# A change to a kernel

A Trainium2 kernel in raw Bass. Each change is traced through the code before it is run; then its result is given, and at the end why.

## The inputs

From the reference program:

~~~python
D_MODEL = 1024
BATCH = 1
SEQ = 256
DEPTH = 2
N_META = 16
EPS = 1e-6
HY_WIDTH = D_MODEL
HY_ORDER = 2
HY_SHORT = 3
HY_BANDS = 16
HY_EMB = 2 * HY_BANDS + 1
HY_FILTER_HIDDEN = 64
HY_DECAY_PCT_SHORT = 0.3
HY_DECAY_PCT_LONG = 1.5
HY_DECAY_TARGET = 1e-2
HY_FILTER_OUT_SCALE = 0.02
LRU_WIDTH = D_MODEL
LRU_BLOCKS = 8
LRU_BLOCK = LRU_WIDTH // LRU_BLOCKS
LRU_CONV = 4
LRU_C = 8.0
LRU_A_MIN = 0.9
LRU_A_MAX = 0.999
RET_HEADS = 4
RET_DK = D_MODEL // RET_HEADS
RET_DV = D_MODEL // RET_HEADS
RET_WIDTH = RET_HEADS * RET_DV
RET_CHUNK = 128
ROPE_BASE = 10000.0
N_BRANCH = 3
BRANCH_WIDTH = D_MODEL
D_FF = ((8 * D_MODEL + 3 * 256 - 1) // (3 * 256)) * 256
OFF_LRU_X = HY_ORDER * HY_WIDTH + HY_WIDTH
OFF_LRU_G = OFF_LRU_X + LRU_WIDTH
OFF_Q = OFF_LRU_G + LRU_WIDTH
OFF_K = OFF_Q + RET_HEADS * RET_DK
OFF_V = OFF_K + RET_HEADS * RET_DK
OFF_G = OFF_V + RET_WIDTH
OFF_MERGE = OFF_G + RET_WIDTH
D_IN = OFF_MERGE + N_BRANCH * D_MODEL
~~~

The reference program's inputs, by name, type and shape:

~~~text
x: float32 [1, 256, 1024]
meta_tokens: float32 [16, 1024]
norm1_g: float32 [2, 1024]
w_in: float32 [2, 1024, 12288]
hy_conv_w: float32 [2, 3, 3072]
hy_conv_b: float32 [2, 3072]
hy_f_w1: float32 [2, 33, 64]
hy_f_b1: float32 [2, 64]
hy_f_w2: float32 [2, 64, 64]
hy_f_b2: float32 [2, 64]
hy_f_w3: float32 [2, 64, 64]
hy_f_b3: float32 [2, 64]
hy_f_freq: float32 [2, 64]
hy_f_wout: float32 [2, 64, 4096]
hy_skip: float32 [2, 2, 1024]
lru_conv_w: float32 [2, 4, 1024]
lru_conv_b: float32 [2, 1024]
lru_gate_w: float32 [2, 2, 2, 8, 128, 128]
lru_gate_b: float32 [2, 2, 2, 1024]
lru_lambda: float32 [2, 2, 1024]
w_branch: float32 [2, 3, 1024, 1024]
w_out: float32 [2, 1024, 1024]
norm2_g: float32 [2, 1024]
ffn_w_gu: float32 [2, 1024, 5632]
ffn_w_down: float32 [2, 2816, 1024]
final_g: float32 [1024]
~~~

## The kernel

This version passes the check below. Parts that the changes do not touch are left out, as marked.

~~~python
from contextlib import ExitStack
import numpy as np
import concourse.bass as bass
from concourse import mybir
P = 128
DEPTH = 2
D_MODEL = 1024
SEQ = 256
N_META = 16
T = SEQ + N_META
EPS = 1e-6
KC = D_MODEL // P
HEADS = 4
D_FF = 2816
FT = D_FF // P
HID = 64
EMB = 33
BANDS = 16
CHUNKS = [(0, 96), (96, 96), (192, 80)]
CM = 96
REM = T - 2 * P
TAIL = 32
ROWS = (P, P, 3 * TAIL)
N_PAT = 3
FW = 2 * 2 * P + N_PAT * P
NF = 512
HALF = 4
RAW = 5
SPL = 4
BANKS = 7
SG = 6
F32 = mybir.dt.float32
F32R = mybir.dt.float32r
ALU = mybir.AluOpType
ACT = mybir.ActivationFunctionType
C_N1, C_N2 = 0, 8
C_HW, C_HB = 16, 88
C_SKIP = 112
C_LW, C_LB = 128, 160
C_GB = 168
C_LAM = 200
N_PAR = 216
C_W1, C_W2, C_W3 = 0, 64, 128
C_B1, C_B2, C_B3, C_FR, C_SGN = 256, 257, 258, 259, 260
N_FIL = 261
def schedule():
    hy = lambda *js: [("hy", j) for j in js]
    lx = lambda *js: [("lx", j) for j in js]
    lg = lambda *js: [("lg", j) for j in js]
    s = [("u", 0)] + hy(16, 17, 18, 19) + [("H",)] + hy(20, 21, 22) + [("Fs", 0, 0)] + hy(23, 0) + [("FK", 0, 0), ("T", 0, 0)] + hy(1, 2) + [("W", 0, 0)] + hy(3) + [("c8",)] + hy(4)
    s += [("I", 0, 0), ("Fs", 0, 1)] + hy(5, 6) + [("FK", 0, 1), ("T", 0, 1)] + hy(7, 8) + [("W", 0, 1)] + hy(9, 10)
    s += [("I", 0, 1), ("Fs", 1, 0)] + hy(11, 12) + [("FK", 1, 0), ("T", 1, 0)] + hy(13, 14) + [("W", 1, 0)]
    s += hy(15) + lx(0, 1) + [("I", 1, 0), ("Fs", 1, 1)] + lx(2, 3) + [("FK", 1, 1), ("T", 1, 1)] + lx(4, 5)
    s += [("W", 1, 1)] + lx(6, 7) + lg(0) + [("I", 1, 1)] + lg(1, 2, 3, 4) + [("LX", 0)] + lg(5, 6) + [("G", 0)] + lg(7)
    m = [(k, 0, j) for j in range(8) for k in ("mg", "mp")] + [("mg", 1, j) for j in range(6)]
    lru = lambda f: [("La", f), 1, ("Lb", f), 2, ("Lc", f), 2, ("Ld", f), 1, ("Le", f), 1, ("Lf", f), 1, ("Lg", f)]
    chain = lru(0) + [("LX", 1), 2, ("G", 1), 1] + lru(1) + [3]
    for c in chain:
        if isinstance(c, tuple):
            s += [c]
# ... lines 61 to 64 left out
        s += [("mp", 1, j)]
        if j + 6 < 8:
            s += [("mg", 1, j + 6)]
    s += [("rq", 0), ("rv", 0), ("qlo", 0), ("rk", 0), ("rg", 0), ("klo", 0)]
    for h in range(HEADS):
        last = h == HEADS - 1
        s += [("RT", h), ("RS", h)]
        s += [("mg", 2, 0), ("mg", 2, 1)] if last else [("rv", h + 1)]
        s += [("RP", h)]
        s += [("mg", 2, 2)] if last else [("rq", h + 1)]
        s += [("RM", h)]
        s += [("mg", 2, 3)] if last else [("qlo", h + 1), ("rk", h + 1)]
        s += [("RV", h)]
        s += [("mg", 2, 4), ("mg", 2, 5)] if last else [("klo", h + 1), ("rg", h + 1)]
    s += [("mp", 2, 0), ("mp", 2, 1), ("mg", 2, 6), ("mg", 2, 7), ("mp", 2, 2), ("ms", 0), ("mp", 2, 3), ("mp", 2, 4),
          ("ms", 1), ("mp", 2, 5), ("mp", 2, 6), ("ms", 2), ("mp", 2, 7), ("ms", 3)]
    for k, n in (("wo", 0), ("dn", 1)):
# ... lines 82 to 115 left out
SPECTRA = [(0, 0), (0, 1), (1, 0), (1, 1), (2, 0)]
def item_jobs(it):
# ... lines 118 to 129 left out
        return [(it, 2)]
    if k in ("RT", "RS"):
        return [((k, it[1], c), 1) for c in range(3)]
    if k in ("u", "La", "Lb", "Lc", "Ld", "Le", "Lf", "Lg", "LX", "qlo", "klo", "ms", "nq", "nf", "c8",
             "H"):
        return []
    return [(it, 1)]
# ... lines 137 to 139 left out
        self.slabs, self.first_slab = [], {}
        self.bank, self.nth = {}, {}
        self.jobs = []
        self.before = {}
# ... lines 144 to 146 left out
        for it in self.items:
# ... lines 148 to 175 left out
    def place(self, it):
        return self.order[it[0]].index(it) + 1
    def jplace(self, job):
        return self.order[("job", job[0])].index(job) + 1
PLAN = Plan()
N_SLAB = len(PLAN.slabs)
NEXT = -(-N_SLAB // (RAW * SPL)) * RAW * SPL
SPLITS = [*range(SPL, N_SLAB), *range(NEXT, NEXT + SPL)]
TOGETHER = {("hy", 16): [("hy", 17), ("hy", 18)],
            ("fg", 0): [("fu", 0), ("fg", 1)]}
U = KC * T * 4
class Signals:
    def __init__(self, sem):
# ... lines 189 to 221 left out
        self.lru_tanh = sem("lru_tanh")
        self.lru_ab = sem("lru_ab")
        self.lru_ix = sem("lru_ix")
        self.lru_th = sem("lru_th")
        self.lru_sq = sem("lru_sq")
        self.lru_b = sem("lru_b")
        self.lru_scan = sem("lru_scan")
        self.lru_sum = sem("lru_sum")
        self.lru_y = sem("lru_y")
        self.l_hi = sem("l_hi")
        self.l_lo = sem("l_lo")
# ... lines 233 to 260 left out
        self.c8_done = sem("c8_done")
# ... lines 262 to 264 left out
def build(nc, h0, slabs, params, filt, wout, fin_g, cfwd, cinv, cfwd_s, cinv_s, rope, decay, window, zfeat, ident_in, out):
    plan = PLAN
    sems = []
    with ExitStack() as ctx:
        def sem(name):
            s = ctx.enter_context(nc.semaphore(name))
            sems.append(s)
            return s
        top = [(nc.sbuf_base + 31) // 32 * 32]
        def at(name, shape, offset, dt=F32):
            size = 4 * int(np.prod(shape[1:]))
            assert offset + size <= nc.sbuf_usable_end, (name, offset, size)
            return nc.alloc_sbuf_tensor_at(name, shape, dt, offset=offset)
        def sb(name, shape, dt=F32):
            t = at(name, shape, top[0], dt)
            top[0] += (4 * int(np.prod(shape[1:])) + 31) // 32 * 32
            return t
# ... lines 282 to 285 left out
        raw = at("raw", [P, RAW, KC * P], top[0] - 4 * RAW * KC * P)
        wh = sb("wh", [P, SPL, KC * P], F32R)
        warm = sb("warm", [P, 1])
        fwd_h = sb("fwd_h", [P, 2, FW], F32R)
        fwd_l = sb("fwd_l", [P, 2, FW], F32R)
        fwd_s = sb("fwd_s", [3 * TAIL, FW], F32R)
        inv_h = sb("inv_h", [P, 2, 2, T], F32R)
        inv_l = sb("inv_l", [P, 2, 2, T], F32R)
        inv_s = sb("inv_s", [P, T], F32R)
        inv_sl = sb("inv_sl", [P // 2, T], F32R)
        cs = sb("cs", [P, 2, T])
        ones = sb("ones", [P, P])
        ident = sb("ident", [P, P])
        zf = sb("zf", [EMB, T])
        par = sb("par", [P, N_PAR])
        fil = sb("fil", [P, N_FIL])
        c8 = sb("c8", [P, 2, 2 * KC])
# ... lines 303 to 305 left out
        ms = sb("ms", [P, T])
# ... lines 307 to 338 left out
        gl = at("gl", [P, KC, T], oL)
        lh = at("lh", [P, KC, T], oE, F32R)
        ll = at("ll", [P, KC, T], oE + U, F32R)
        lth = at("lth", [P, 2, HALF, T], oC)
        lr = at("lr", [P, 2, HALF, T], oD)
        li = at("li", [P, 2, HALF, T], oG)
        la2 = at("la2", [P, 2, HALF, T], U0)
# ... lines 346 to 351 left out
        rv = at("rv", [P, 2, T], o + 8704)
# ... lines 353 to 364 left out
        raw_fwd, raw_inv = at("raw_fwd", [P, 2, FW], oA), at("raw_inv", [P, 2, 2, T], oA + 8 * FW)
        raw_fs, raw_is = at("raw_fs", [3 * TAIL, FW], oA + 32768), at("raw_is", [P, T], oA + 32768 + 4 * FW)
        ps = ctx.enter_context(nc.psum_tensor("ps", [P, BANKS + 1, 512], F32))
# ... lines 368 to 372 left out
        S = Signals(sem)
        def made(job):
            b, n = plan.nth[job]
            return full[b], n
# ... lines 377 to 391 left out
        def rope_place(it):
            return [i for i in plan.items if i[0] in ("rq", "rk")].index(it) + 1
        def slab_used(n):
            if n < plan.first_down:
                job = plan.slab_job[n]
                return (S.pair_slab, job) if isinstance(job, int) else made(job)
            m = n - plan.first_down + 1
            if (8 * m) % FT == 0:
                return made(("dn", 8 * m // FT - 1))
            return down_slab, m - m // 11
        def split_count(n):
            return SPLITS.index(n) + 1
        def last_in_slot(n, slots):
            m = n - slots
            while m >= N_SLAB:
                m -= slots
            return m if m >= 0 else None
        def hy_dst(j):
            return (x1, x2, z)[j // KC][:, j % KC]
        def bank(job, m=P, n=T):
            return ps[0:m, plan.bank[job], 0:n]
        def pair(job):
            b = plan.bank[job]
            return ps[:, b:b + 2, 0:T]
        def load_params(eng, layer):
            return eng.dma_start(par[:], params[bass.ds(layer, 1)].rearrange("a p n -> p (a n)"))
        def load_fil(eng, layer):
            return eng.dma_start(fil[:], filt[bass.ds(layer, 1)].rearrange("a p n -> p (a n)"))
        def load_window(eng, f):
            return eng.dma_start(win[:], window[:, :, f * NF:(f + 1) * NF])
        def load_wout(eng, k):
            return eng.dma_start(wo_t[:], wout[bass.ds(k, 1)].rearrange("a p n -> p (a n)"))
        TWO_PI = 2 * np.pi
        PI_A = 6.28125
        PI_B = float(np.float32(TWO_PI - PI_A))
        PI_C = float(TWO_PI - PI_A - PI_B)
        PI_LE = 3.1415925
        MAGIC = 1.5 * 2.0 ** 23
        def mlp_argument(i, src, link):
            m = HID if i < 2 else P
            a, b, t = marg[0:m, 0], marg[0:m, 1], marg[0:m, 2]
            col = (C_B1, C_B2, C_B3)[i]
            link(nc.vector.tensor_scalar(t, src, fil[0:m, col:col + 1], fil[0:m, C_FR:C_FR + 1], ALU.add, ALU.mult))
            link(nc.vector.tensor_scalar(b, t, 1 / TWO_PI, MAGIC, ALU.mult, ALU.add))
            link(nc.vector.tensor_scalar(b, b, MAGIC, None, ALU.subtract))
            for p_ in (PI_A, PI_B, PI_C):
                link(nc.vector.scalar_tensor_tensor(out=t, in0=b, scalar=-p_, in1=t, op0=ALU.mult, op1=ALU.add))
            return nc.vector.tensor_scalar(a, t, PI_LE, -PI_LE, ALU.min, ALU.max)
        def mlp_sine(i):
            dst = (mact[0:HID, 0], mact[0:HID, 1], hdn_s[:])[i]
            return nc.scalar.activation(dst, marg[0:HID, 0] if i < 2 else marg[:, 0], ACT.Sin)
        def mlp_product(i, dst):
            w = (fil[0:EMB, C_W1:C_W1 + HID], fil[0:HID, C_W2:C_W2 + HID], fil[0:HID, C_W3:C_W3 + P])[i]
            return nc.tensor.matmul(dst[0:HID if i < 2 else P, 0:T], w, mact[0:HID, i - 1] if i else zf[:],
                                    start=True, stop=True)
        def features(link):
            link(nc.vector.memset(hdn_s[HID:P, 0:1], 0.0))
            return nc.vector.tensor_scalar(hdn_d[:], hdn_s[:], fil[:, C_SGN:C_SGN + 1], None, ALU.mult)
        c_h, c_net, c_slab, c_mat, c_rest = sem("c_h"), sem("c_net"), sem("c_slab"), sem("c_mat"), sem("c_rest")
        c_ones, c_sq, c_ms, c_rec, c_rstd = sem("c_ones"), sem("c_sq"), sem("c_ms"), sem("c_rec"), sem("c_rstd")
        c_mlp, c_arg, c_sin, c_feat, c_step = sem("c_mlp"), sem("c_arg"), sem("c_sin"), sem("c_feat"), sem("c_step")
        c_wh, c_wl, c_hi, c_lo = sem("c_wh"), sem("c_wl"), sem("c_hi"), sem("c_lo")
        with nc.Block() as block:
            @block.sync
            def _(sp):
                sp.dma_start(h[:, 0:4], h0[:, 0:4]).then_inc(c_h, 16)
                sp.dma_start(h[:, 4:8], h0[:, 4:8]).then_inc(c_h, 16)
                sp.dma_start(zf[:], zfeat).then_inc(c_net, 16)
                load_fil(sp, 0).then_inc(c_net, 16)
                for n in range(SPL):
                    sp.dma_start(raw[:, n], slabs[n]).then_inc(c_slab, 16)
                sp.dma_start(raw_fwd[:], cfwd).then_inc(c_mat, 16)
                sp.dma_start(raw_inv[:], cinv).then_inc(c_mat, 16)
                sp.dma_start(raw_fs[:], cfwd_s).then_inc(c_mat, 16)
                sp.dma_start(raw_is[:], cinv_s).then_inc(c_mat, 16)
                load_params(sp, 0).then_inc(c_rest, 16)
                load_window(sp, 0).then_inc(c_rest, 16)
                load_wout(sp, 0).then_inc(c_rest, 16)
                sp.dma_start(cs[:], rope).then_inc(c_rest, 16)
                sp.dma_start(ident[:], ident_in).then_inc(c_rest, 16)
                sp.dma_start(finp[:], fin_g).then_inc(c_rest, 16)
                sp.wait_ge(c_rest, 16 * 6)
            @block.scalar
            def _(act):
                act.wait_ge(c_h, 32)
                for j in range(KC):
                    nc.scalar.activation(utmp[:, j], h[:, j], ACT.Square).then_inc(c_sq, 1)
                for i in range(3):
                    act.wait_ge(c_arg, i + 1)
                    mlp_sine(i).then_inc(c_sin, 1)
                act.wait_ge(c_rec, 1)
                nc.scalar.activation(rstd[:], ms[:], ACT.Sqrt).then_inc(c_rstd, 1)
                act.wait_ge(c_slab, 16 * SPL)
                for n in range(SPL):
                    nc.scalar.activation(wh[:, n], raw[:, n], ACT.Copy).then_inc(c_wh, 1)
                act.wait_ge(c_mat, 16 * 4)
                nc.scalar.activation(fwd_h[:], raw_fwd[:], ACT.Copy).then_inc(c_hi, 1)
                nc.scalar.activation(inv_h[:], raw_inv[:], ACT.Copy).then_inc(c_hi, 1)
                nc.scalar.activation(fwd_s[:], raw_fs[:], ACT.Copy).then_inc(c_hi, 1)
                nc.scalar.activation(inv_s[:], raw_is[:], ACT.Copy).then_inc(c_hi, 1)
                act.wait_ge(c_rstd, 1)
                act.wait_ge(c_hi, 4)
            @block.tensor
            def _(pe):
                pe.wait_ge(c_ones, 1)
                for j in range(KC):
                    pe.wait_ge(c_sq, j + 1)
                    ins = nc.tensor.matmul(ps[:, BANKS, 0:T], ones[:], utmp[:, j], start=(j == 0), stop=(j == KC - 1))
                ins.then_inc(c_ms, 1)
                for i in range(3):
                    if i == 0:
                        pe.wait_ge(c_net, 32)
                    else:
                        pe.wait_ge(c_sin, i)
                    mlp_product(i, ps[:, i]).then_inc(c_mlp, 1)
            @block.vector
            def _(dve):
                steps = [0]
                def link(ins):
                    steps[0] += 1
                    ins.then_inc(c_step, 1)
                    dve.wait_ge(c_step, steps[0])
                nc.vector.memset(ones[:], 1.0).then_inc(c_ones, 1)
                dve.wait_ge(c_ms, 1)
                link(nc.vector.tensor_scalar(ms[:], ps[:, BANKS, 0:T], 1.0 / D_MODEL, EPS, ALU.mult, ALU.add))
                for i in range(3):
                    dve.wait_ge(c_mlp, i + 1)
                    mlp_argument(i, ps[0:HID if i < 2 else P, i, 0:T], link).then_inc(c_arg, 1)
                    if i == 0:
                        nc.vector.reciprocal(ms[:], ms[:]).then_inc(c_rec, 1)
                dve.wait_ge(c_sin, 3)
                features(link).then_inc(c_feat, 1)
                for n in range(SPL):
                    dve.wait_ge(c_wh, n + 1)
                    nc.vector.tensor_tensor(wl[:, n], raw[:, n], wh[:, n].bitcast(F32), ALU.subtract).then_inc(c_wl, 1)
                dve.wait_ge(c_hi, 1)
                nc.vector.tensor_tensor(fwd_l[:], raw_fwd[:], fwd_h[:].bitcast(F32), ALU.subtract).then_inc(c_lo, 1)
                dve.wait_ge(c_hi, 2)
                nc.vector.tensor_tensor(inv_l[:], raw_inv[:], inv_h[:].bitcast(F32), ALU.subtract).then_inc(c_lo, 1)
                dve.wait_ge(c_hi, 3)
                mid = slice(TAIL, 2 * TAIL)
                nc.vector.tensor_tensor(fwd_s[mid], raw_fs[mid], fwd_s[mid].bitcast(F32), ALU.subtract).then_inc(c_lo, 1)
                dve.wait_ge(c_hi, 4)
                nc.vector.tensor_tensor(inv_sl[:], raw_is[0:P // 2], inv_s[0:P // 2].bitcast(F32),
                                        ALU.subtract).then_inc(c_lo, 1)
                dve.wait_ge(c_feat, 1)
                dve.wait_ge(c_wl, SPL)
                dve.wait_ge(c_lo, 4)
        def layer_body(layer, block):
            @block.sync
            def _(sp):
                for n in SPLITS:
                    if last_in_slot(n, RAW) is not None:
                        sp.wait_ge(*slab_used(last_in_slot(n, RAW)))
                    row = layer * N_SLAB + (n if n < N_SLAB else N_SLAB + n - NEXT)
                    sp.dma_start(raw[:, n % RAW], slabs[bass.ds(row, 1)].rearrange("a p n -> p (a n)")) \
                        .then_inc(raw_in[n % RAW], 16)
                    if n == plan.first_slab[("fg", 8)]:
                        sp.wait_ge(S.u_f32, 2 * KC)
                        load_params(sp, layer + 1).then_inc(S.par_next, 16)
                        load_fil(sp, layer + 1).then_inc(S.par_next, 16)
                sp.wait_ge(S.par_next, 32)
            @block.gpsimd
            def _(pool):
                n = 0
                for it in plan.items:
                    if it[0] == "W":
                        for c in range(2):
                            t = (tmp_a, tmp_b)[c]
                            pool.wait_ge(S.z_prod, 3 * n + c + 1)
                            nc.gpsimd.tensor_tensor(t[:, 0], t[:, 0], t[:, 1], ALU.subtract).then_inc(S.pq, 1)
                            nc.gpsimd.tensor_tensor(t[:, 2], t[:, 2], t[:, 3], ALU.add).then_inc(S.pq, 1)
                        n += 1
                    if it[0] == "La":
                        f = it[1]
                        pool.wait_ge(S.gate_done, 16 * (f + 1))
                        for d in range(2):
                            nc.gpsimd.tensor_tensor(li[:, d], li[:, d], xc[:, 4 * f:4 * f + 4], ALU.mult).then_inc(S.lru_ix, 1)
                    if it[0] in ("rq", "rk"):
                        a, b = rot["qk".index(it[0][1])]
                        pool.wait_ge(S.rope_ab, rope_place(it))
                        nc.gpsimd.tensor_tensor(a[:, 0], a[:, 0], b[:, 1], ALU.subtract).then_inc(S.rope_f, 1)
                        nc.gpsimd.tensor_tensor(a[:, 1], a[:, 1], b[:, 0], ALU.add).then_inc(S.rope_f, 1)
            @block.scalar
            def _(act):
                steps = [0]
                splits = [0]
                def link(ins):
                    steps[0] += 1
                    ins.then_inc(act_step, 1)
                    act.wait_ge(act_step, steps[0])
                def split_to(n):
                    while splits[0] < len(SPLITS) and SPLITS[splits[0]] < n:
                        m = SPLITS[splits[0]]
                        act.wait_ge(raw_in[m % RAW], 16 * sum(q % RAW == m % RAW for q in SPLITS[:splits[0] + 1]))
                        act.wait_ge(*slab_used(last_in_slot(m, SPL)))
                        nc.scalar.activation(wh[:, m % SPL], raw[:, m % RAW], ACT.Copy).then_inc(slab_hi, 1)
                        splits[0] += 1
                def rnd(dst, src):
                    return nc.scalar.activation(dst, src, ACT.Copy)
                def load_filter(k):
                    act.wait_ge(S.sd_win, 6 * k)
                    act.wait_ge(*made(("Fs", (k - 1) // 2, (k - 1) % 2, 2, 1)))
                    load_window(act, k % 2).then_inc(win_in, 16)
                    load_wout(act, layer * 4 + k).then_inc(win_in, 16)
                c = {}
                def nth(name):
                    c[name] = c.get(name, 0) + 1
                    return c[name]
                for it in plan.items:
                    k = it[0]
                    split_to(plan.first_slab[it] + SPL)
                    if k == "M":
                        act.wait_ge(S.mlp_arg, it[1] + 1)
                        mlp_sine(it[1]).then_inc(S.mlp_sin, 1)
                    if k == "Fs":
                        for n in range(6):
# ... lines 609 to 656 left out
                    if k == "nf":
                        nc.scalar.activation(warm[:], ones[:, 0:1], ACT.Sqrt)
                        act.wait_ge(S.ms_rec, it[1] + 1)
                        nc.scalar.activation(rstd[:], ms[:], ACT.Sqrt).then_inc(S.rstd_done, 1)
                    if k == "u":
                        for j in range(KC):
# ... lines 663 to 676 left out
                    if k == "lg":
                        act.wait_ge(*made(it))
                        if it[1] == 0:
                            act.wait_ge(S.sd_win, 24)
                            act.wait_ge(*made(("Fs", 1, 1, 2, 1)))
                        nc.scalar.activation(gl[:, it[1]], bank(it), ACT.Gelu_apprx_tanh).then_inc(S.lg_done, 1)
                    if k == "LX":
                        f = it[1]
# ... lines 685 to 688 left out
                    if k == "G":
                        f = it[1]
                        if f == 1:
                            act.wait_ge(S.lru_scan, 2)
                        else:
                            act.wait_ge(S.b_lo, KC)
# ... lines 695 to 704 left out
                    if k in ("La", "Lb"):
                        f = it[1]
                        if k == "La":
                            act.wait_ge(S.gate_done, 16 * (f + 1))
                            act.wait_ge(S.c8_done, 2)
                        else:
                            act.wait_ge(S.lru_tanh, 8 * (f + 1))
                        for d in range(2):
                            for n in range(HALF):
                                col = d * KC + HALF * f + n
                                if k == "La":
                                    nc.scalar.activation(lth[:, d, n], lr[:, d, n], ACT.Tanh,
                                                             scale=c8[:, 0, col:col + 1]).then_inc(S.lru_tanh, 1)
                                else:
                                    nc.scalar.activation(lr[:, d, n], lr[:, d, n], ACT.Exp,
                                                             scale=c8[:, 1, col:col + 1]).then_inc(S.lru_ab, 1)
                    if k == "Ld":
                        act.wait_ge(S.lru_th, it[1] + 1)
                        nc.scalar.activation(lth[:], lth[:], ACT.Sqrt).then_inc(S.lru_sq, 1)
                    if k == "Lg":
                        f = it[1]
                        act.wait_ge(S.lru_y, f + 1)
                        rnd(lh[:, 4 * f:4 * f + 4], lth[:, 0]).then_inc(S.l_hi, 1)
                    if k == "mg":
                        s = (plan.place(it) - 1) % SG
# ... lines 730 to 735 left out
                    if k == "rv":
                        split_to(plan.first_slab[it] + 1 + SPL)
                        act.wait_ge(*made(it))
                        if it[1] == 0:
                            act.wait_ge(S.l_lo, 2)
                        nc.scalar.copy(rv[:], pair(it)).then_inc(S.rv_done, 1)
                    if k in ("rq", "rk"):
                        split_to(plan.first_slab[it] + 1 + SPL)
# ... lines 744 to 766 left out
                            act.wait_ge(S.b_lo, KC + it[1])
                        nc.scalar.copy(ry[:], pair(it)).then_inc(S.y_done, 1)
                    if k == "RM":
                        act.wait_ge(S.mean_done, it[1] + 1)
                        nc.scalar.activation(rsq[:], ry[:], ACT.Square).then_inc(S.rsq_done, 1)
                    if k == "RV":
                        act.wait_ge(S.var_rec, it[1] + 1)
                        nc.scalar.activation(rstd[:], ms[:], ACT.Sqrt).then_inc(S.rstd_r, 1)
                        act.wait_ge(S.yb_done, it[1] + 1)
                        rnd(bh[:, 2 * it[1]:2 * it[1] + 2], ry[:]).then_inc(S.b_hi, 1)
# ... lines 777 to 796 left out
            def _(dve):
                steps = [0]
                splits = [0]
                def link(ins):
                    steps[0] += 1
                    ins.then_inc(dve_step, 1)
                    dve.wait_ge(dve_step, steps[0])
                def split_to(n):
                    while splits[0] < len(SPLITS) and SPLITS[splits[0]] < n:
                        m = SPLITS[splits[0]]
                        dve.wait_ge(slab_hi, splits[0] + 1)
                        nc.vector.tensor_tensor(wl[:, m % RAW], raw[:, m % RAW], wh[:, m % SPL].bitcast(F32),
                                                ALU.subtract).then_inc(slab_lo, 1)
                        splits[0] += 1
                def rest(dst, src, hi):
                    return nc.vector.tensor_tensor(dst, src, hi.bitcast(F32), ALU.subtract)
                c = {}
                def nth(name):
                    c[name] = c.get(name, 0) + 1
                    return c[name]
                last3 = slice(2 * TAIL, 3 * TAIL)
                for it in plan.items:
# ... lines 819 to 846 left out
                        def lo(n):
                            cc, x = n // 2, n % 2
                            dve.wait_ge(S.sd_hi, nth("sd_hi"))
                            if cc < 2:
                                rest(sp_l[:, cc, x], tmp_a[:, n % 4], sp_h[:, cc, x]).then_inc(S.sd_lo, 1)
                            else:
                                rest(sd_s[last3, x], tmp_a[last3, n % 4], sd_s[last3, x]).then_inc(S.sd_lo, 1)
# ... lines 854 to 888 left out
                        def lo(cc):
                            for x in range(2):
                                dve.wait_ge(S.pq_hi, nth("pq_hi"))
                                rest(sp_l[:, cc, x], (tmp_a, tmp_b)[cc][:, 2 * x], sp_h[:, cc, x]).then_inc(S.pq_lo, 1)
# ... lines 893 to 928 left out
                    if k == "nf":
                        n = it[1]
                        dve.wait_ge(S.ms_sum, n + 1)
                        link(nc.vector.tensor_scalar(ms[:], ps[:, BANKS, 0:T], 1.0 / D_MODEL, EPS, ALU.mult, ALU.add))
                        nc.vector.reciprocal(ms[:], ms[:]).then_inc(S.ms_rec, 1)
                        if n:
                            split_to(NEXT + SPL)
# ... lines 936 to 948 left out
                    if k == "hy":
# ... lines 950 to 956 left out
                        nc.vector.scalar_tensor_tensor(out=y[:, 0:T - 1], in0=x[:, 1:T], scalar=par[:, col:col + 1],
                                                           in1=y[:, 0:T - 1], op0=ALU.mult, op1=ALU.add).then_inc(S.hy_done, 1)
                    if k == "lx":
                        j = it[1]
# ... lines 961 to 974 left out
                        rest(ll[:, 4 * f:4 * f + 4], xc[:, 4 * f:4 * f + 4], lh[:, 4 * f:4 * f + 4]).then_inc(S.lx_lo, 1)
                    if k == "G":
                        split_to(plan.first_slab[it] + 2 + SPL)
                    if k == "Lc":
                        flat = lambda t: t.rearrange("p a b t -> p (a b t)")
                        dve.wait_ge(S.lru_ab, 8 * (it[1] + 1))
                        link(nc.vector.tensor_tensor(la2[:], lr[:], lr[:], ALU.mult))
                        nc.vector.scalar_tensor_tensor(out=flat(lth[:]), in0=flat(la2[:]), scalar=1.0,
                                                           in1=flat(lth[:]), op0=ALU.add, op1=ALU.mult).then_inc(S.lru_th, 1)
                    if k == "Le":
                        dve.wait_ge(S.lru_sq, it[1] + 1)
                        dve.wait_ge(S.lru_ix, 2 * (it[1] + 1))
                        nc.vector.tensor_tensor(li[:], li[:], lth[:], ALU.mult).then_inc(S.lru_b, 1)
                    if k in ("Le", "Lf"):
                        f, d = it[1], "ef".index(k[1])
                        way = (lambda t: t, lambda t: t[:, ::-1])[d]
                        dve.wait_ge(S.lru_b, f + 1)
                        for n in range(HALF):
                            ins = nc.vector.tensor_tensor_scan(way(la2[:, d, n]), way(lr[:, d, n]), way(li[:, d, n]), 0.0,
                                                               ALU.mult, ALU.add)
                        ins.then_inc(S.lru_scan, 1)
                    if k == "Lg":
                        f = it[1]
                        dve.wait_ge(S.lru_scan, 2 * (f + 1))
                        link(nc.vector.tensor_tensor(lth[:, 0], la2[:, 0], la2[:, 1], ALU.add))
                        nc.vector.tensor_tensor(lth[:, 0], lth[:, 0], gl[:, 4 * f:4 * f + 4], ALU.mult).then_inc(S.lru_y, 1)
                        dve.wait_ge(S.l_hi, f + 1)
                        rest(ll[:, 4 * f:4 * f + 4], lth[:, 0], lh[:, 4 * f:4 * f + 4]).then_inc(S.l_lo, 1)
                    if k == "mp":
                        b, j = it[1:]
# ... lines 1005 to 1010 left out
                        else:
                            dve.wait_ge(S.mp_done, 8 * b)
                            link(nc.vector.tensor_tensor(s, s, bank(it), ALU.mult))
                            nc.vector.tensor_tensor(merged[:, j], merged[:, j], s, ALU.add).then_inc(S.mp_done, 1)
                    if k in ("rq", "rk"):
                        r = rope_place(it)
# ... lines 1017 to 1035 left out
                        def lo(cc):
                            cn = CHUNKS[cc][1]
                            n = nth("sc_lo")
                            dve.wait_ge(S.sc_hi, n)
                            rest(sc_l[0:cn, cc], sc[0:cn, n % 2], sc_h[0:cn, cc]).then_inc(S.sc_lo, 1)
# ... lines 1041 to 1092 left out
                def free(job):
                    for j in plan.before[job]:
                        reader, n = freed(j)
                        pe.wait_ge(reader, n)
                def passes(dst, tiles):
                    n = len(tiles)
                    for i, (sh, sl, mh, ml) in enumerate(tiles):
                        nc.tensor.matmul(dst, sh, mh, start=(i == 0), stop=False)
                        nc.tensor.matmul(dst, sl, mh, start=False, stop=False)
                        ins = nc.tensor.matmul(dst, sh, ml, start=False, stop=(i == n - 1))
                    return ins
                def weight(slab, t):
                    return wh[:, slab % SPL, t * P:(t + 1) * P], wl[:, slab % RAW, t * P:(t + 1) * P]
                def wait_split(n):
                    if n >= SPL:
                        pe.wait_ge(slab_lo, split_count(n))
                def project(dst, xh, xl, ready=None):
                    n = slab_at[0]
                    slab_at[0] += 1
                    wait_split(n)
                    for t in range(KC):
                        if ready:
                            pe.wait_ge(ready[0], ready[1][t])
                        (sh, sl), first = weight(n, t), t == 0
                        nc.tensor.matmul(dst, sh, xh[:, t], start=first, stop=False)
                        nc.tensor.matmul(dst, sl, xh[:, t], start=False, stop=False)
                        ins = nc.tensor.matmul(dst, sh, xl[:, t], start=False, stop=(t == KC - 1))
                    return ins
                def transform(dst, columns, terms):
                    n = len(terms)
                    for i, (vh, vl, vs, at_) in enumerate(terms):
                        cols = slice(columns + at_, columns + at_ + P)
                        for p in range(2):
                            nc.tensor.matmul(dst, fwd_h[:, p, cols], vh(p), start=(i == p == 0), stop=False)
                            nc.tensor.matmul(dst, fwd_l[:, p, cols], vh(p), start=False, stop=False)
                            nc.tensor.matmul(dst, fwd_h[:, p, cols], vl(p), start=False, stop=False)
                        ins = nc.tensor.matmul(dst, fwd_s[:, cols], vs, start=False, stop=(i == n - 1))
                    return ins
# ... lines 1131 to 1317 left out
            def _(dve):
                for j in range(KC):
                    nc.vector.scalar_tensor_tensor(out=utmp[:, j, N_META:T], in0=h[:, j, N_META:T],
                                                   scalar=finp[:, j:j + 1], in1=rstd[:, N_META:T],
                                                   op0=ALU.mult, op1=ALU.mult).then_inc(e_y, 1)
            @block.sync
            def _(sp):
                for q in range(4):
                    sp.wait_ge(e_y, 2 * q + 2)
                    sp.dma_start(out[:, 2 * q:2 * q + 2], utmp[:, 2 * q:2 * q + 2, N_META:T]).then_inc(e_out, 16)
                sp.wait_ge(e_out, 64)
# ... lines 1329 to 1332 left out
    def chunked(a):
        r = np.zeros((CM, 3, *a.shape[1:]), np.float32)
        for c, (c0, cn) in enumerate(CHUNKS):
            r[:cn, c] = a[c0:c0 + cn]
        return r
    def rows(a):
        return np.ascontiguousarray(a[:2 * P].reshape(2, P, -1).transpose(1, 0, 2)).astype(np.float32)
# ... lines 1340 to 1346 left out
    cinv = rows(np.concatenate([ic, is_], 1)).reshape(P, 2, 2, T)
    cinv_s = np.concatenate(2 * [ic[2 * P:], -ic[2 * P:], is_[2 * P:], is_[2 * P:]]).astype(np.float32)
# ... lines 1349 to 1353 left out
    lg = np.log1p(-(2.0 ** (-5.0 - np.arange(HEADS))))
    decay = chunked((np.exp(dist[:, None, :] * lg[None, :, None]) / 16.0))
    tn = (np.arange(T, dtype=np.float32) / np.float32(T - 1)).astype(np.float64)
    lo, hi = np.log(1e-2) / 1.5, np.log(1e-2) / 0.3
# ... lines 1358 to 1364 left out
    zfeat = np.concatenate([tn[:, None], np.cos(w), np.sin(w)], 1).T.astype(np.float32)
# ... lines 1366 to 1371 left out
    slabs = np.empty((DEPTH * N_SLAB + SPL, P, KC, P), f32)
    for l in range(DEPTH):
        tiles = lambda w: w.reshape(w.shape[0] // P, P, w.shape[1] // P, P)
        src = {
            "in": tiles(i["w_in"][l]).transpose(2, 1, 0, 3),
            "branch": np.concatenate([tiles(i["w_branch"][l, b]).transpose(2, 1, 0, 3) for b in range(3)]),
            "out": tiles(i["w_out"][l]).transpose(2, 1, 0, 3),
            "gate": i["lru_gate_w"][l].reshape(4, 4, 2, P, P).transpose(1, 3, 2, 0, 4).reshape(4, P, KC, P),
            "gu": tiles(i["ffn_w_gu"][l]).transpose(2, 1, 0, 3),
# ... lines 1381 to 1408 left out
def kernel(**inputs):
    import concourse.bacc as bacc
    from concourse.bass_utils import run_bass_kernel_spmd as run
    arrays = lay_out({n: np.asarray(v) for n, v in inputs.items()})
    nc = bacc.Bacc("TRN2", target_bir_lowering=False, num_devices=1)
    aps = {n: nc.dram_tensor(n, a.shape, F32, kind="ExternalInput").ap() for n, a in arrays.items()}
    out = nc.dram_tensor("out", (P, KC, SEQ), F32, kind="ExternalOutput").ap()
    build(nc, out=out, **aps)
    r = run(nc, [arrays], core_ids=[0])
    got = r.results[0]["out"]
    return np.ascontiguousarray(got.transpose(2, 1, 0)).reshape(1, SEQ, D_MODEL)
~~~

## The check

Each version is built for the chip and then run in the instruction-level simulator with its race detector on. The run must end, and the outputs must be finite and agree with the reference within bounds. A version can fail by a data race, a semaphore race, a deadlock, NaN or inf, wrong values, a read of memory that it has not written, or a refusal by the build. The simulator fills memory that was never written with NaN and refuses most reads of bytes that still belong to an earlier tile.

## Change 1, to the kernel above

~~~diff
--- before.py
+++ after.py
@@ -51,10 +51,11 @@
     s += [("I", 0, 0), ("Fs", 0, 1)] + hy(5, 6) + [("FK", 0, 1), ("T", 0, 1)] + hy(7, 8) + [("W", 0, 1)] + hy(9, 10)
     s += [("I", 0, 1), ("Fs", 1, 0)] + hy(11, 12) + [("FK", 1, 0), ("T", 1, 0)] + hy(13, 14) + [("W", 1, 0)]
     s += hy(15) + lx(0, 1) + [("I", 1, 0), ("Fs", 1, 1)] + lx(2, 3) + [("FK", 1, 1), ("T", 1, 1)] + lx(4, 5)
-    s += [("W", 1, 1)] + lx(6, 7) + lg(0) + [("I", 1, 1)] + lg(1, 2, 3, 4) + [("LX", 0)] + lg(5, 6) + [("G", 0)] + lg(7)
+    s += [("W", 1, 1)] + lx(6, 7) + lg(0) + [("I", 1, 1)] + lg(1, 2, 3, 4) + [("LX", 0)] + lg(5) + [("LX", 1)] + lg(6) + [("G", 0)] + lg(7)
     m = [(k, 0, j) for j in range(8) for k in ("mg", "mp")] + [("mg", 1, j) for j in range(6)]
-    lru = lambda f: [("La", f), 1, ("Lb", f), 2, ("Lc", f), 2, ("Ld", f), 1, ("Le", f), 1, ("Lf", f), 1, ("Lg", f)]
-    chain = lru(0) + [("LX", 1), 2, ("G", 1), 1] + lru(1) + [3]
+    lru = lambda f: [("La", f), 1, ("Lb", f), ("Lc", f), 3, ("Lt", f), 1, ("Ld", f), 1, ("Le", f), 1, ("Lf", f), ("Lg", f), 2,
+                     ("Lh", f)]
+    chain = lru(0)[:-2] + [1, ("G", 1), ("Lh", 0), 2] + lru(1) + [3]
     for c in chain:
         if isinstance(c, tuple):
             s += [c]
@@ -65,7 +66,7 @@
         s += [("mp", 1, j)]
         if j + 6 < 8:
             s += [("mg", 1, j + 6)]
-    s += [("rq", 0), ("rv", 0), ("qlo", 0), ("rk", 0), ("rg", 0), ("klo", 0)]
+    s += [("rq", 0), ("rv", 0), ("qlo", 0), ("rk", 0), ("klo", 0), ("rg", 0)]
     for h in range(HEADS):
         last = h == HEADS - 1
         s += [("RT", h), ("RS", h)]
@@ -73,9 +74,9 @@
         s += [("RP", h)]
         s += [("mg", 2, 2)] if last else [("rq", h + 1)]
         s += [("RM", h)]
-        s += [("mg", 2, 3)] if last else [("qlo", h + 1), ("rk", h + 1)]
+        s += [("mg", 2, 3)] if last else [("qlo", h + 1), ("rk", h + 1), ("klo", h + 1)]
         s += [("RV", h)]
-        s += [("mg", 2, 4), ("mg", 2, 5)] if last else [("klo", h + 1), ("rg", h + 1)]
+        s += [("mg", 2, 4), ("mg", 2, 5)] if last else [("rg", h + 1)]
     s += [("mp", 2, 0), ("mp", 2, 1), ("mg", 2, 6), ("mg", 2, 7), ("mp", 2, 2), ("ms", 0), ("mp", 2, 3), ("mp", 2, 4),
           ("ms", 1), ("mp", 2, 5), ("mp", 2, 6), ("ms", 2), ("mp", 2, 7), ("ms", 3)]
     for k, n in (("wo", 0), ("dn", 1)):
@@ -130,7 +131,7 @@
         return [(it, 2)]
     if k in ("RT", "RS"):
         return [((k, it[1], c), 1) for c in range(3)]
-    if k in ("u", "La", "Lb", "Lc", "Ld", "Le", "Lf", "Lg", "LX", "qlo", "klo", "ms", "nq", "nf", "c8",
+    if k in ("u", "La", "Lb", "Lc", "Lt", "Ld", "Le", "Lf", "Lg", "Lh", "LX", "qlo", "klo", "ms", "nq", "nf", "c8",
              "H"):
         return []
     return [(it, 1)]
@@ -222,6 +223,8 @@
         self.lru_tanh = sem("lru_tanh")
         self.lru_ab = sem("lru_ab")
         self.lru_ix = sem("lru_ix")
+        self.lru_a2 = sem("lru_a2")
+        self.lru_b1 = sem("lru_b1")
         self.lru_th = sem("lru_th")
         self.lru_sq = sem("lru_sq")
         self.lru_b = sem("lru_b")
@@ -447,23 +450,24 @@
         def features(link):
             link(nc.vector.memset(hdn_s[HID:P, 0:1], 0.0))
             return nc.vector.tensor_scalar(hdn_d[:], hdn_s[:], fil[:, C_SGN:C_SGN + 1], None, ALU.mult)
-        c_h, c_net, c_slab, c_mat, c_rest = sem("c_h"), sem("c_net"), sem("c_slab"), sem("c_mat"), sem("c_rest")
+        c_h, c_net, c_rest = sem("c_h"), sem("c_net"), sem("c_rest")
+        c_slab, c_mat = [sem(f"c_slab{n}") for n in range(SPL)], [sem(f"c_mat{n}") for n in range(4)]
         c_ones, c_sq, c_ms, c_rec, c_rstd = sem("c_ones"), sem("c_sq"), sem("c_ms"), sem("c_rec"), sem("c_rstd")
         c_mlp, c_arg, c_sin, c_feat, c_step = sem("c_mlp"), sem("c_arg"), sem("c_sin"), sem("c_feat"), sem("c_step")
         c_wh, c_wl, c_hi, c_lo = sem("c_wh"), sem("c_wl"), sem("c_hi"), sem("c_lo")
         with nc.Block() as block:
             @block.sync
             def _(sp):
+                sp.dma_start(zf[:], zfeat).then_inc(c_net, 16)
+                load_fil(sp, 0).then_inc(c_net, 16)
                 sp.dma_start(h[:, 0:4], h0[:, 0:4]).then_inc(c_h, 16)
                 sp.dma_start(h[:, 4:8], h0[:, 4:8]).then_inc(c_h, 16)
-                sp.dma_start(zf[:], zfeat).then_inc(c_net, 16)
-                load_fil(sp, 0).then_inc(c_net, 16)
                 for n in range(SPL):
-                    sp.dma_start(raw[:, n], slabs[n]).then_inc(c_slab, 16)
-                sp.dma_start(raw_fwd[:], cfwd).then_inc(c_mat, 16)
-                sp.dma_start(raw_inv[:], cinv).then_inc(c_mat, 16)
-                sp.dma_start(raw_fs[:], cfwd_s).then_inc(c_mat, 16)
-                sp.dma_start(raw_is[:], cinv_s).then_inc(c_mat, 16)
+                    sp.dma_start(raw[:, n], slabs[n]).then_inc(c_slab[n], 16)
+                sp.dma_start(raw_fwd[:], cfwd).then_inc(c_mat[0], 16)
+                sp.dma_start(raw_inv[:], cinv).then_inc(c_mat[1], 16)
+                sp.dma_start(raw_fs[:], cfwd_s).then_inc(c_mat[2], 16)
+                sp.dma_start(raw_is[:], cinv_s).then_inc(c_mat[3], 16)
                 load_params(sp, 0).then_inc(c_rest, 16)
                 load_window(sp, 0).then_inc(c_rest, 16)
                 load_wout(sp, 0).then_inc(c_rest, 16)
@@ -473,37 +477,40 @@
                 sp.wait_ge(c_rest, 16 * 6)
             @block.scalar
             def _(act):
+                def slab_hi_part(n):
+                    act.wait_ge(c_slab[n], 16)
+                    nc.scalar.activation(wh[:, n], raw[:, n], ACT.Copy).then_inc(c_wh, 1)
+                def sine(i):
+                    act.wait_ge(c_arg, i + 1)
+                    mlp_sine(i).then_inc(c_sin, 1)
+                sine(0)
                 act.wait_ge(c_h, 32)
                 for j in range(KC):
                     nc.scalar.activation(utmp[:, j], h[:, j], ACT.Square).then_inc(c_sq, 1)
-                for i in range(3):
-                    act.wait_ge(c_arg, i + 1)
-                    mlp_sine(i).then_inc(c_sin, 1)
+                sine(1)
+                for n in range(SPL):
+                    slab_hi_part(n)
+                sine(2)
+                for n, (hi, src) in enumerate(((fwd_h, raw_fwd), (inv_h, raw_inv), (fwd_s, raw_fs), (inv_s, raw_is))):
+                    act.wait_ge(c_mat[n], 16)
+                    nc.scalar.activation(hi[:], src[:], ACT.Copy).then_inc(c_hi, 1)
                 act.wait_ge(c_rec, 1)
                 nc.scalar.activation(rstd[:], ms[:], ACT.Sqrt).then_inc(c_rstd, 1)
-                act.wait_ge(c_slab, 16 * SPL)
-                for n in range(SPL):
-                    nc.scalar.activation(wh[:, n], raw[:, n], ACT.Copy).then_inc(c_wh, 1)
-                act.wait_ge(c_mat, 16 * 4)
-                nc.scalar.activation(fwd_h[:], raw_fwd[:], ACT.Copy).then_inc(c_hi, 1)
-                nc.scalar.activation(inv_h[:], raw_inv[:], ACT.Copy).then_inc(c_hi, 1)
-                nc.scalar.activation(fwd_s[:], raw_fs[:], ACT.Copy).then_inc(c_hi, 1)
-                nc.scalar.activation(inv_s[:], raw_is[:], ACT.Copy).then_inc(c_hi, 1)
                 act.wait_ge(c_rstd, 1)
                 act.wait_ge(c_hi, 4)
             @block.tensor
             def _(pe):
+                pe.wait_ge(c_net, 32)
+                mlp_product(0, ps[:, 0]).then_inc(c_mlp, 1)
+                pe.wait_ge(c_sin, 1)
+                mlp_product(1, ps[:, 1]).then_inc(c_mlp, 1)
                 pe.wait_ge(c_ones, 1)
                 for j in range(KC):
                     pe.wait_ge(c_sq, j + 1)
                     ins = nc.tensor.matmul(ps[:, BANKS, 0:T], ones[:], utmp[:, j], start=(j == 0), stop=(j == KC - 1))
                 ins.then_inc(c_ms, 1)
-                for i in range(3):
-                    if i == 0:
-                        pe.wait_ge(c_net, 32)
-                    else:
-                        pe.wait_ge(c_sin, i)
-                    mlp_product(i, ps[:, i]).then_inc(c_mlp, 1)
+                pe.wait_ge(c_sin, 2)
+                mlp_product(2, ps[:, 2]).then_inc(c_mlp, 1)
             @block.vector
             def _(dve):
                 steps = [0]
@@ -512,18 +519,20 @@
                     ins.then_inc(c_step, 1)
                     dve.wait_ge(c_step, steps[0])
                 nc.vector.memset(ones[:], 1.0).then_inc(c_ones, 1)
+                def argument(i):
+                    dve.wait_ge(c_mlp, i + 1)
+                    mlp_argument(i, ps[0:HID if i < 2 else P, i, 0:T], link).then_inc(c_arg, 1)
+                argument(0)
+                argument(1)
                 dve.wait_ge(c_ms, 1)
                 link(nc.vector.tensor_scalar(ms[:], ps[:, BANKS, 0:T], 1.0 / D_MODEL, EPS, ALU.mult, ALU.add))
-                for i in range(3):
-                    dve.wait_ge(c_mlp, i + 1)
-                    mlp_argument(i, ps[0:HID if i < 2 else P, i, 0:T], link).then_inc(c_arg, 1)
-                    if i == 0:
-                        nc.vector.reciprocal(ms[:], ms[:]).then_inc(c_rec, 1)
-                dve.wait_ge(c_sin, 3)
-                features(link).then_inc(c_feat, 1)
+                argument(2)
+                nc.vector.reciprocal(ms[:], ms[:]).then_inc(c_rec, 1)
                 for n in range(SPL):
                     dve.wait_ge(c_wh, n + 1)
                     nc.vector.tensor_tensor(wl[:, n], raw[:, n], wh[:, n].bitcast(F32), ALU.subtract).then_inc(c_wl, 1)
+                dve.wait_ge(c_sin, 3)
+                features(link).then_inc(c_feat, 1)
                 dve.wait_ge(c_hi, 1)
                 nc.vector.tensor_tensor(fwd_l[:], raw_fwd[:], fwd_h[:].bitcast(F32), ALU.subtract).then_inc(c_lo, 1)
                 dve.wait_ge(c_hi, 2)
@@ -567,6 +576,19 @@
                         pool.wait_ge(S.gate_done, 16 * (f + 1))
                         for d in range(2):
                             nc.gpsimd.tensor_tensor(li[:, d], li[:, d], xc[:, 4 * f:4 * f + 4], ALU.mult).then_inc(S.lru_ix, 1)
+                    if it[0] == "Lc":
+                        pool.wait_ge(S.lru_ab, 8 * (it[1] + 1))
+                        for d in range(2):
+                            nc.gpsimd.tensor_tensor(la2[:, d], lr[:, d], lr[:, d], ALU.mult).then_inc(S.lru_a2, 1)
+                    if it[0] == "Le":
+                        pool.wait_ge(S.lru_sq, 2 * (it[1] + 1))
+                        nc.gpsimd.tensor_tensor(li[:, 1], li[:, 1], lth[:, 1], ALU.mult).then_inc(S.lru_b1, 1)
+                    if it[0] == "Lg":
+                        f = it[1]
+                        pool.wait_ge(S.lru_scan, 2 * (f + 1))
+                        nc.gpsimd.tensor_tensor(lth[:, 0], la2[:, 0], la2[:, 1], ALU.add).then_inc(S.lru_sum, 1)
+                        pool.wait_ge(S.lru_sum, f + 1)
+                        nc.gpsimd.tensor_tensor(lth[:, 0], lth[:, 0], gl[:, 4 * f:4 * f + 4], ALU.mult).then_inc(S.lru_y, 1)
                     if it[0] in ("rq", "rk"):
                         a, b = rot["qk".index(it[0][1])]
                         pool.wait_ge(S.rope_ab, rope_place(it))
@@ -707,6 +729,8 @@
                         if k == "La":
                             act.wait_ge(S.gate_done, 16 * (f + 1))
                             act.wait_ge(S.c8_done, 2)
+                            if f:
+                                act.wait_ge(S.l_lo, f)
                         else:
                             act.wait_ge(S.lru_tanh, 8 * (f + 1))
                         for d in range(2):
@@ -719,9 +743,10 @@
                                     nc.scalar.activation(lr[:, d, n], lr[:, d, n], ACT.Exp,
                                                              scale=c8[:, 1, col:col + 1]).then_inc(S.lru_ab, 1)
                     if k == "Ld":
-                        act.wait_ge(S.lru_th, it[1] + 1)
-                        nc.scalar.activation(lth[:], lth[:], ACT.Sqrt).then_inc(S.lru_sq, 1)
-                    if k == "Lg":
+                        for d in range(2):
+                            act.wait_ge(S.lru_th, 2 * it[1] + d + 1)
+                            nc.scalar.activation(lth[:, d], lth[:, d], ACT.Sqrt).then_inc(S.lru_sq, 1)
+                    if k == "Lh":
                         f = it[1]
                         act.wait_ge(S.lru_y, f + 1)
                         rnd(lh[:, 4 * f:4 * f + 4], lth[:, 0]).then_inc(S.l_hi, 1)
@@ -767,6 +792,7 @@
                             act.wait_ge(S.b_lo, KC + it[1])
                         nc.scalar.copy(ry[:], pair(it)).then_inc(S.y_done, 1)
                     if k == "RM":
+                        nc.scalar.activation(warm[:], ones[:, 0:1], ACT.Sqrt)
                         act.wait_ge(S.mean_done, it[1] + 1)
                         nc.scalar.activation(rsq[:], ry[:], ACT.Square).then_inc(S.rsq_done, 1)
                     if k == "RV":
@@ -975,29 +1001,25 @@
                         rest(ll[:, 4 * f:4 * f + 4], xc[:, 4 * f:4 * f + 4], lh[:, 4 * f:4 * f + 4]).then_inc(S.lx_lo, 1)
                     if k == "G":
                         split_to(plan.first_slab[it] + 2 + SPL)
-                    if k == "Lc":
-                        flat = lambda t: t.rearrange("p a b t -> p (a b t)")
-                        dve.wait_ge(S.lru_ab, 8 * (it[1] + 1))
-                        link(nc.vector.tensor_tensor(la2[:], lr[:], lr[:], ALU.mult))
-                        nc.vector.scalar_tensor_tensor(out=flat(lth[:]), in0=flat(la2[:]), scalar=1.0,
-                                                           in1=flat(lth[:]), op0=ALU.add, op1=ALU.mult).then_inc(S.lru_th, 1)
+                    if k == "Lt":
+                        for d in range(2):
+                            dve.wait_ge(S.lru_a2, 2 * it[1] + d + 1)
+                            nc.vector.scalar_tensor_tensor(out=lth[:, d], in0=la2[:, d], scalar=1.0, in1=lth[:, d],
+                                                           op0=ALU.add, op1=ALU.mult).then_inc(S.lru_th, 1)
                     if k == "Le":
-                        dve.wait_ge(S.lru_sq, it[1] + 1)
-                        dve.wait_ge(S.lru_ix, 2 * (it[1] + 1))
-                        nc.vector.tensor_tensor(li[:], li[:], lth[:], ALU.mult).then_inc(S.lru_b, 1)
+                        dve.wait_ge(S.lru_sq, 2 * it[1] + 1)
+                        dve.wait_ge(S.lru_ix, 2 * it[1] + 1)
+                        nc.vector.tensor_tensor(li[:, 0], li[:, 0], lth[:, 0], ALU.mult).then_inc(S.lru_b, 1)
                     if k in ("Le", "Lf"):
                         f, d = it[1], "ef".index(k[1])
                         way = (lambda t: t, lambda t: t[:, ::-1])[d]
-                        dve.wait_ge(S.lru_b, f + 1)
+                        dve.wait_ge((S.lru_b, S.lru_b1)[d], f + 1)
                         for n in range(HALF):
                             ins = nc.vector.tensor_tensor_scan(way(la2[:, d, n]), way(lr[:, d, n]), way(li[:, d, n]), 0.0,
                                                                ALU.mult, ALU.add)
                         ins.then_inc(S.lru_scan, 1)
-                    if k == "Lg":
+                    if k == "Lh":
                         f = it[1]
-                        dve.wait_ge(S.lru_scan, 2 * (f + 1))
-                        link(nc.vector.tensor_tensor(lth[:, 0], la2[:, 0], la2[:, 1], ALU.add))
-                        nc.vector.tensor_tensor(lth[:, 0], lth[:, 0], gl[:, 4 * f:4 * f + 4], ALU.mult).then_inc(S.lru_y, 1)
                         dve.wait_ge(S.l_hi, f + 1)
                         rest(ll[:, 4 * f:4 * f + 4], lth[:, 0], lh[:, 4 * f:4 * f + 4]).then_inc(S.l_lo, 1)
                     if k == "mp":
~~~

### Trace

1. Hunks in order.
- Schedule: `("LX", 1)` moves between `lg(5)` and `lg(6)`. The LRU stages become La, Lb, Lc, Lt, Ld, Le, Lf, Lg, Lh, and `("G", 1)` comes before `("Lh", 0)`.
- `klo` moves before `rg`, and before `RV`.
- `item_jobs`: Lt and Lh join the items without jobs.
- Semaphores: `lru_a2` and `lru_b1` are new. `c_slab` and `c_mat` become four each.
- Startup: DMA order, ACT order, PE order and DVE order change. Touched, among others: utmp, marg, mact, hdn_s, ms, rstd, PSUM banks 0, 1, 2 and 7.
- Pool: takes la2 = lr*lr, li[:,1]*lth[:,1], and the Lg sum and product.
- ACT: La waits `l_lo`; Ld is halved; the rounding moves to Lh; RM gains a `warm` write.
- DVE: Lt replaces Lc; Le covers half 0; the scans wait on two semaphores; Lh keeps only the remainder.

2. Does the chain still consume m exactly? m holds 16 + 6 = 22 items. The old integers gave 8 + 2 + 1 + 8 + 3 = 22. The new `lru(f)` sums 1+3+1+1+1+2 = 9. `lru(0)[:-2]` drops the final 2 and `("Lh", 0)`, leaving 7. The total is 7+1+2+9+3 = 22, so nothing is lost, and Lh 0 is put back by the chain.

3. Startup, can it deadlock? PE waits `c_net` 32 and makes product 0 (`c_mlp` 1). DVE argument(0) gives `c_arg` 1, ACT sine(0) gives `c_sin` 1, PE product 1 gives `c_mlp` 2, and DVE argument(1) gives `c_arg` 2. ACT meanwhile does the squares, PE sums them to `c_ms`, and ACT sine(1) gives `c_sin` 2. PE product 2 gives `c_mlp` 3, DVE argument(2) gives `c_arg` 3, ACT finishes four slabs and then sine(2). The reciprocal needs no ACT work after `c_arg` 3, so `c_rec` arrives. There is no cycle.

4. Are marg and ms reused safely? argument(1) overwrites marg after `c_mlp` 2, which PE issues after `c_sin` 1, so sine(0) has read it. argument(2) stands likewise behind `c_sin` 2. The ms scaling is linked before argument(2), and the reciprocal follows. PE writing bank 7 while DVE reads bank 0 or 1 involves different banks, so there is no collision in the sense of the Trainium skill's PSUM page.

5. Formerly marg and mact were first written after `c_ms`, when utmp was dead. Now argument(0) and sine(0) overlap the squares in utmp. Do these buffers share bytes? Their placement is in left-out lines. This stays open and is carried as a risk, not a finding.

6. Split DMA semaphores. `c_slab[n]` gets one DMA of 16 and ACT waits 16 before `wh[:, n]`. `c_mat[n]` pairs cfwd with fwd_h, cinv with inv_h, cfwd_s with fwd_s and cinv_s with inv_s, in the same order as the enumerate. The full 16 means landed, as the DMA page says. DVE reads raw only after `c_wh` or `c_hi`, which lie behind those waits. The eight extra semaphores are a small growth against the 256 on the core, of which some are reserved; the full count is not visible.

7. Pool Lc, f=0: `pool.wait_ge(S.lru_ab, 8)`, the eight Exp results. It writes la2[:,0] and la2[:,1], `lru_a2` 1 and 2. The old writer was DVE, so does some earlier DVE user of U0 escape ordering? `lru_ab` follows `gate_done` 16, which follows the PE gate products. These need the DVE remainder in ll; the PE wait on it is in left-out lines but unchanged in kind. DVE issues that after its `u` and hyena work. Both operands are SBUF, so Pool is allowed.

8. Lt: DVE waits `lru_a2` 2f+d+1, giving 1, 2 for f=0 and 3, 4 for f=1. It reads lth[:, d], whose Tanh completed before Exp started (`lru_tanh` 8(f+1)). It increments `lru_th` 1..4, which Ld takes as 2f+d+1. The [P, 4, 272] operands replace a flattened row; they have fewer free dimensions than the `li[:]` product had, and they are dense.

9. Pool Le reads li[:,1], which Pool itself wrote at La. The GPSIMD page warns that successive Pool instructions are not a barrier between cores. Here `lru_sq` 2(f+1) follows `lru_th`, which follows `lru_a2` 2(f+1), the completion of later Pool instructions; each core works its own 16 partitions in order. The earlier product is therefore complete. Then `lru_b1` f+1 lets the second scan go.

10. DVE Le: `lru_sq` 2f+1 covers lth[:,0], `lru_ix` 2f+1 covers li[:,0]. For f=1 these are 3 and 3. The first scan waits `lru_b` f+1, the second `lru_b1` f+1. The scans write la2[:, d] after Lt read both halves, since `lru_b` sits behind `lru_th` on DVE's own queue and `lru_b1` behind `lru_sq` 2(f+1).

11. Pool Lg: `lru_scan` 2(f+1) covers both scans. The sum goes to lth[:,0], whose last reader, the DVE product, precedes the first scan. `pool.wait_ge(S.lru_sum, f + 1)` closes the sum before its reuse. `S.lru_sum` is declared already and has no other printed increment. gl for f=0 came from ACT before La 0, hence before any scan.

12. G 1 ahead of Lh 0: ACT waits `lru_scan` 2, after which li and lr have no reader left: Pool's square and products all feed the scans. Lh 0 then waits `lru_y` 1 and rounds lth[:,0] into lh[:, 0:4]. The gate products of half 0 are finished by `gate_done` 16.

13. Next, La 1 writes lth. Its last readers are the Lh 0 rounding and remainder; `act.wait_ge(S.l_lo, f)` with f=1 demands the DVE remainder, itself behind `l_hi` 1. For Pool's Lc 1, la2's last reader is Pool's own Lg 0, closed by the `lru_sum` wait. DVE meets Lh 0 before Lt 1, so `l_lo` 1 comes and the wait cannot cycle.

14. After the half 1 work, later owners of these bytes see `l_lo` 2 or `l_hi` 2, which stand behind `lru_y` 2. That covers Pool's last reads of la2 and gl.

15. LX 1 early: it writes lh[:, 4:8] and ll[:, 4:8]; xc is complete after lx 7. Gates of half 0 use tiles 0 to 3, if the block layout holds. The old LX 1 also ran amid the branch-0 items, so bh and merged cannot share those bytes. Whether hyena leftovers at oE are guarded for f=1 rests on left-out lines of the ACT LX branch.

16. klo before RV: rk(h+1) already stood before RV(h), and its Pool results depend only on the DVE rope work before klo. RS(h) is read out by RP(h), earlier than this point. The exact klo waits are left out, but no printed wait turns round.

17. `warm` in RM: ACT writes a buffer no printed line reads, from `ones`, as at `nf`. Nothing depends on it.

18. Weighing: no printed line yields a failure. The riskiest printed new access is Pool's in-place work on lth[:,0] beside ACT's La 1 rewrite, closed by `act.wait_ge(S.l_lo, f)`. Two placements stay unseen: marg against utmp, and the guard of the early LX 1. If either bites, a data race would be met first. The forecast is a pass.

Verdict before the run: it passes the check (chance of passing: 77 in 100).

### Result

The version passed the check.

## Why change 1 passed

A near version failed with a data race:

~~~text
RaceCondition: Single-core race (core 0)
WRITE(lth_104) without proper synchronization with prior op READ(lth_104) which is DVE instruction #370, but this WRITE is only synchronized with DVE instructions through #366.
Prior Instruction I-4095 : DVE TensorTensor wait:S[l_hi]>=1 out=[dt.float32r@ll_103_set:[[2176, 128], [1, 1088]]] in=[dt.float32@lth_104_set:[[2176, 128], [1, 1088]], dt.float32@lh_102_set:[[2176, 128], [1, 1088]]] op=AluOpType.subtract  update:S[l_lo]++1
[cut]
~~~

From that version to this one:

~~~diff
--- before.py
+++ after.py
@@ -730,4 +730,6 @@
                             act.wait_ge(S.gate_done, 16 * (f + 1))
                             act.wait_ge(S.c8_done, 2)
+                            if f:
+                                act.wait_ge(S.l_lo, f)
                         else:
                             act.wait_ge(S.lru_tanh, 8 * (f + 1))
~~~

The change could most easily have broken where `lth` is reused. `Lh` 0 has two readers of `lth[:, 0]`: ACT rounds it into `lh`, and DVE subtracts to make `ll`. `La` 1 then writes all of `lth` with Tanh on ACT. ACT's `S.lru_y` wait covers Pool's work, but not DVE's read.

The near version differs only by lacking `if f: act.wait_ge(S.l_lo, f)`. Its message names the DVE subtract I-4095, which waits `l_hi` >= 1, reads `lth_104` and increments `l_lo`, as a read that a later write to `lth` does not follow. The DVE read is #370, and the write was ordered only through #366. With f = 1 the added wait demands `l_lo` 1, which that subtract itself raises. DVE meets `Lh` 0 before `Lt` 1, so the wait cannot cycle.

The old kernel had no such wait. There `("LX", 1)` and `("G", 1)` followed `Lg` 0, so `gate_done` 32 likely implied the remainder through DVE order and `lx_lo`; the PE wait is left out. The change moves both ahead of `("Lh", 0)`.

The deciding rule, that a rewrite must be ordered after every reader on another engine, comes from the message; the skill's overview page says the same of unsynchronised access.

On a chip. No chip run of this version is shown, and a pass in the simulator leaves that open.

The trace in hindsight. The forecast was right. Step 13 decided it: it names the remainder as a last reader and the `l_lo` wait as its guard.

Step 18 misplaces that guard: "Pool's in-place work on lth[:,0]", "closed by" the `l_lo` wait. Pool's work is already closed by `act.wait_ge(S.lru_y, f + 1)` in `Lh` 0; `l_lo` closes DVE's read.

Step 5 names the wrong work in part: `argument(0)` does not overlap the squares, since ACT waits `c_arg` 1 before them. What can also run beside them is PE's product 1, which reads `mact`, and DVE's `argument(1)`, which writes `marg`; the question about shared bytes stands.

Step 6's "eight extra semaphores" fits only the whole change: eight replace two there, six net, and `lru_a2` and `lru_b1` make eight.

The pass settles, for the simulator, the doubts on `marg` against `utmp` (step 5) and the early `LX` 1 (step 15). Steps 5, 7, 14, 15 and 16 leaned on left-out lines; 15 also inferred placement from the old order.

To carry over. When a schedule change moves a producer chain ahead of a buffer's last reader on another engine, check that the next writer still waits on that reader's own completion, since the old order may have supplied it indirectly.
